# A change to a kernel

A Trainium2 kernel in raw Bass. Each change is traced through the code before it is run; then its result is given, and at the end why.

## The inputs

From the reference program:

~~~python
D_MODEL = 1024
BATCH = 1
SEQ = 512
DEPTH = 2
N_META = 16
NORM_EPS = 1e-6
SSM_D_INNER = 2 * D_MODEL
SSM_HEAD_DIM = 64
SSM_HEADS = SSM_D_INNER // SSM_HEAD_DIM
SSM_GROUPS = 4
SSM_HEADS_PER_GROUP = SSM_HEADS // SSM_GROUPS
SSM_STATE = 128
SSM_CONV = 4
SSM_CHUNK = 256
SSM_CONV_DIM = SSM_D_INNER + 2 * SSM_GROUPS * SSM_STATE
SSM_IN_DIM = SSM_D_INNER + SSM_CONV_DIM + SSM_HEADS
SB_HEAD_DIM = 64
SB_HEADS = D_MODEL // SB_HEAD_DIM
SB_WIDTH = SB_HEADS * SB_HEAD_DIM
SB_Q_BLOCK = 128
D_FF = 256 * ((8 * D_MODEL // 3 + 255) // 256)
FFN_CONV = 3
CHUNK = 64
LEFT_CHUNKS = 8
BAND = LEFT_CHUNKS + 1
ATTN_HEAD_DIM = 64
ATTN_HEADS = D_MODEL // ATTN_HEAD_DIM
MAX_REL = 256
DN_HEAD_DIM = 128
DN_HEADS = D_MODEL // DN_HEAD_DIM
DN_WIDTH = DN_HEADS * DN_HEAD_DIM
CONV_K = 4
D_FF_2 = 4 * D_MODEL
EPS = 1e-6
N_MIXERS = 2
N_ATTN_LAYERS = (DEPTH + 1) // 2
N_DN_LAYERS = DEPTH // 2
_drawn_inputs = setup_inputs
def setup_inputs(seed=0):
    out = dict(first_inputs(seed))
    for name, value in second_inputs(seed + 1).items():
        if name != "x":
            out[name + "_2"] = value
    return out
def setup_inputs(seed=0):
    import zlib
    import numpy as np
    out = dict(_drawn_inputs(seed))
    spreads = {}
    factors = {'kv_norm': 4.79,
     'sb_norm': 8.0,
     'ffn_norm': 2.884,
     'ffn_conv_b': 2.796,
     'attn_norm_2': 8.0,
     'attn_rel_bias_2': 4.111,
     'dn_norm_2': 3.619,
     'dn_head_norm_2': 6.276,
     'mlp_norm_2': 3.118,
     'final_norm_2': 2.872}
    for name, (base, spread) in spreads.items():
        noise = np.random.default_rng([zlib.crc32(name.encode()), seed]).standard_normal(out[name].shape)
        drawn = base * np.exp(spread * noise) if base else spread * noise
        out[name] = jnp.asarray(drawn.astype(out[name].dtype))
    for name, factor in factors.items():
        out[name] = (out[name] * factor).astype(out[name].dtype)
    return out
~~~

## The kernel

This version passes the check below. Parts that the changes do not touch are left out, as marked.

~~~python
from contextlib import ExitStack
import concourse.bass as bass
from concourse import mybir
F32 = mybir.dt.float32
F32R = mybir.dt.float32r
ACT = mybir.ActivationFunctionType
ALU = mybir.AluOpType
AX = mybir.AxisListType.X
P = 128
D = 1024
KT = D // P
META = 16
# ... lines 13 to 65 left out
LBLK = [(128 * i, min(P, LA - 128 * i), LA - 128 * i) for i in range(5)]
LOFF = [0, 528, 928, 1200, 1344]
LT_IN = SEQ + 4
LPK = 1360
LBANK = [[(0, 0, 0, 256), (1, 0, 256, 272)], [(2, 0, 128, 400)], [(3, 0, 256, 272)],
         [(3, 272, 384, 144)], [(3, 416, 512, 16)]]
SBANK = [[(0, 0, 0, 416), (1, 400, 416, 112)], [(1, 0, 128, 400)], [(2, 0, 256, 272)],
         [(2, 272, 384, 144)], [(2, 416, 512, 16)]]
def build_program(nc, slabs, params, x_in, rel_in, consts_in, out):
    ctx = ExitStack()
    with ctx:
        sems = {}
        def S(name):
            if name not in sems:
                sems[name] = ctx.enter_context(nc.semaphore(name))
            return sems[name]
# ... lines 82 to 94 left out
        xl, _ = place("x_lo", [P, KT, LA], F32R)
# ... lines 96 to 101 left out
        X, X0 = place("mix_x", [P, 16, LA])
        B, B0 = place("mix_b", [P, 5, D])
# ... lines 104 to 118 left out
        neg_ones = cst[:, P:2 * P]
        neg_tri = cst[:, 2 * P:3 * P]
# ... lines 121 to 129 left out
        ps = ctx.enter_context(nc.psum_tensor("ps", [P, 8, 512], F32))
# ... lines 131 to 141 left out
        def col(name, k=0, rows=slice(0, P)):
            return par[rows, PARAM_AT[name] + k:PARAM_AT[name] + k + 1]
# ... lines 144 to 180 left out
        def gemm(pe, name, hi, lo, T, blocks=KT, ready=None, between=None, norm=None):
            s0, t0, kgs = SLAB0[name], TILE0[name], KGS[name]
            def body(j, i):
                slot, kg = (s0 + j) % RING, j % kgs
                tslot = (t0 + j // kgs) % 2
                pe.wait_ge(S("w_lo"), s0 + j + 1 + 4 * i)
# ... lines 187 to 216 left out
        def blocks_pe(pe, s, bank, hi, lo, b0, b1, k0, start, stop, T=LA):
# ... lines 218 to 226 left out
        def gemm_lead(pe, name, hi, lo, k, ready, T):
            s0, t0 = SLAB0[name], TILE0[name]
            def part(j, b0, b1):
                for b in range(b0, b1):
                    if j == 0:
                        pe.wait_ge(ready[0], ready[1] + b + 1)
                    mm = blocks_pe(pe, s0 + j, 2 * ((t0 + j) % 2), hi, lo, b, b + 1, b, b == 0, b == k - 1, T)
                return mm
            for j in range(2):
                pe.wait_ge(S("w_lo"), s0 + j + 1)
# ... lines 237 to 240 left out
            for j in range(2, KT):
                pe.wait_ge(S("w_lo"), s0 + j + 1)
# ... lines 243 to 276 left out
        def residual_dve(dve, name, T, split=None, join=False):
            s0, kgs = SLAB0[name], KGS[name]
            def lows(u):
                for kg in range(kgs):
                    s = s0 + u * kgs + kg
                    if s + AHEAD < N_SLABS:
                        slab_lo(dve, s)
            for u in range(KT):
                if not join:
                    lows(u)
                dve.wait_ge(S("slab_done"), s0 + (u + 1) * kgs)
# ... lines 288 to 309 left out
        def residual_act(act, name, T, n=None, split=None, join=False, first=0):
            s0, kgs = SLAB0[name], KGS[name]
            for u in range(KT):
                for kg in range(kgs):
                    s = s0 + u * kgs + kg
                    if s >= s0 + first and s + AHEAD < N_SLABS:
# ... lines 316 to 549 left out
        later_r = take("later", P, dt=F32R)
# ... lines 551 to 577 left out
        CB, BT, X_T, U = 0, 1, 2, 7
# ... lines 579 to 585 left out
        def packed(i, t):
            return LOFF[i] + t - LBLK[i][0]
# ... lines 588 to 603 left out
        def ssd_pe(pe):
# ... lines 605 to 611 left out
            def rows_to_tokens():
# ... lines 613 to 620 left out
                for i, (s0, n, _) in enumerate(LBLK):
                    pe.transpose(ps[0:n, 7, 32 * i:32 * i + 32], source_rows[:, s0:s0 + n], ident[R32, R32])
# ... lines 623 to 625 left out
            def bcast(hh):
# ... lines 627 to 629 left out
                pe.matmul(ps[:, b0, :], pick, a_two[:, 0:SEQ], start=True, stop=False, skip_group_check=True)
                mm = pe.matmul(ps[:, b0, :].rearrange("p (a t) -> p a t", a=4), sel_r[:],
                               later_r[:].rearrange("p (a t) -> p a t", a=1).to_broadcast((P, 4, P)),
                               start=False, stop=True, skip_group_check=True)
# ... lines 634 to 640 left out
            def prep(g, k):
# ... lines 642 to 644 left out
                if k == CB:
                    for s0, n, _ in LBLK[:4]:
                        mm = pe.matmul(ps[:, b, s0:s0 + P], bc_t[:, g, s0:s0 + P], bc_t[:, GROUPS + g, s0:s0 + P],
# ... lines 648 to 651 left out
                elif k < U:
                    s0, n, _ = LBLK[k - X_T]
                    for f in range(4):
                        mm = pe.transpose(ps[0:n, b, P * f:P * f + P], X[:, 4 * g + f, s0:s0 + n], ident[:])
# ... lines 656 to 660 left out
            def y_pair(p):
# ... lines 662 to 668 left out
                for i in range(4):
                    for po, d, hh in both:
                        pe.matmul(ps[po:po + 64, Y_BANK, P * i:P * i + P], x_tok[:, g % 2, i, d:d + 64],
                                  dec[:, hh % 4, P * i:P * i + P], start=True, stop=True, skip_group_check=True)
                for po, d, hh in both:
                    pe.matmul(ps[po:po + 64, Y_BANK + 1, 0:META], x_tok[:, g % 2, 3, d:d + 64], ext[:, hh, :],
                              start=True, stop=False, skip_group_check=True)
                for po, d, hh in both:
                    pe.matmul(ps[po:po + 64, Y_BANK + 1, 0:META], x_tok[0:META, g % 2, 4, d:d + 64], corner[0:META, hh, :],
                              start=False, stop=True, skip_group_check=True)
                if p % 4 == 0:
                    pe.wait_ge(S("ssd_prep_taken"), PREPS * (g + 1))
                for c in range(3):
                    t0, n = CHUNK[c + 1]
                    mm = pe.matmul(ps[:, Y_BANK + 1, META + t0 - P:META + t0 - P + n], st_t[:, g % 2, c, f:f + P],
                                   bc_t[:, GROUPS + g, t0:t0 + n], start=True, stop=True, skip_group_check=True)
# ... lines 685 to 756 left out
        def ssd_act(act):
# ... lines 758 to 769 left out
            conv_stage_act(act, "xs", 8, "ssd_conv_b", 32, LA, lambda k: tile_of(X, k, LA))
# ... lines 771 to 809 left out
            def group_hi(g, f):
                t = 4 * g + f
                act.wait_ge(S("hg_full"), t + 1)
                act.activation(hg_hi[:, t, :], X[:, t, :], ACT.Copy).then_inc(S("hg_hi"), 1)
            def take_prep(g, k):
# ... lines 815 to 820 left out
                elif k < U:
                    n = LBLK[k - X_T][1]
# ... lines 823 to 826 left out
            def square_y(g, f):
# ... lines 828 to 833 left out
                act.activation(sqb[:] if f else gsq[g % 2][:], X[:, t, :], ACT.Square).then_inc(S("ssd_gsq"), 1)
            for j in range(XT):
                if j:
                    slab_hi(act, Z0 + j)
                if j == 2:
# ... lines 839 to 841 left out
                    for rows, k in ((R32, 0), (R_LO, SSM_HEADS), (R_NONE, 0)):
                        act.activation(pick_r[rows, :], ident[rows, k:k + SSM_HEADS], ACT.Copy)
# ... lines 844 to 900 left out
        def ssd_dve(dve):
# ... lines 902 to 985 left out
            def take_y(p):
# ... lines 987 to 990 left out
                dve.scalar_tensor_tensor(X[:, p, :], X[:, p, :], skip, y[:, 0:LA], ALU.mult, ALU.add)
                dve.tensor_tensor(into[:, p % 2, :], ps[:, Y_BANK + 1, META:META + LA - P], into[:, p % 2, :], ALU.mult)\
                   .then_inc(S("ssd_y_taken"), 1)
            def add_into(p):
                dve.wait_ge(S("ssd_y_taken"), p + 1)
                dve.tensor_tensor(X[:, p, P:LA], X[:, p, P:LA], into[:, p % 2, :], ALU.add).then_inc(S("ssd_gated"), 1)
            def gate_y(p):
# ... lines 998 to 1000 left out
                dve.tensor_tensor(X[:, p, :], X[:, p, :], z_t[:, p, :], ALU.mult).then_inc(S("ssd_gated"), 1)
            def group_full(g, f):
                t = 4 * g + f
                dve.wait_ge(S("ssd_grs"), g + 1)
                dve.scalar_tensor_tensor(X[:, t, :], X[:, t, :], col("ssd_gate_norm", t), rstd[:], ALU.mult,
                                         ALU.mult).then_inc(S("hg_full"), 1)
            def group_lo(g, f):
                t = 4 * g + f
                dve.wait_ge(S("hg_hi"), t + 1)
                dve.tensor_tensor(hg_lo[:, t, :], X[:, t, :], hg_hi[:, t, :].bitcast(F32),
# ... lines 1011 to 1118 left out
        sp_t = take("softplus", 2, LPK)
        sw_t = take("weights", 2, LPK)
        sp_lo = sb("sb_softplus_lo", 2, LPK, dt=F32R, at=PAD_AT)
        sp_hi0 = sb("sb_softplus_hi0", LBLK[0][2], dt=F32R, at=SQB_AT)
        sp_hi1 = sb("sb_softplus_hi1", LOFF[4] - LOFF[1], dt=F32R, at=CST_AT + 4 * 4 * P)
        tri_r = sb("sb_tri", P, dt=F32R, at=SQA_AT + 4 * LBLK[1][2])
        SP_SPLIT = ((sp_hi1[:, LOFF[2] - LOFF[1]:LOFF[4] - LOFF[1]], LOFF[2], LOFF[4], 0),
                    (sp_hi1[:, 0:LOFF[2] - LOFF[1]], LOFF[1], LOFF[2], 1),
                    (sp_hi0[:, 416:LOFF[1]], 416, LOFF[1], 1),
                    (sp_hi0[:, 0:416], 0, 416, 2))
        run_t = {1: sb("sb_run1", LBLK[1][2], at=SQA_AT), 2: sb("sb_run2", LBLK[2][2], at=RVAR_AT),
                 3: sb("sb_run3", LBLK[3][2], at=RVAR_AT + 4 * LBLK[2][2])}
        q_swap = sb("sb_q_swap", LA - P, at=CST_AT + 4 * 12 * P)
        o_hi = sb("o_hi", KT, LA, dt=F32R, at=X0)
        o_lo = sb("o_lo", KT, LA, dt=F32R, at=X0 + KT * LA * 4)
        SB_PARTS = [((4, 3, 2), ((4, 2, 416, 512, 16), (3, 2, 272, 384, 144), (2, 2, 0, 256, 272)),
                     ((P, 2, 0, LOFF[2], 416), (META, 2, 416, LOFF[4], 16)),
                     ((P, LOFF[2], LOFF[4]), (META, LOFF[4], LPK))),
                    ((1,), ((1, 1, 0, 128, 400), (0, 1, 400, 416, 112)),
                     ((P, 1, 0, LOFF[1], 400), (P, 1, 400, 416, 112)), ((P, 416, LOFF[2]),)),
                    ((0,), ((0, 0, 0, 0, 416),), ((P, 0, 0, 0, 416),), ((P, 0, 416),))]
        NH = 16
        SV, TV0 = SLAB0["vq"], TILE0["vq"]
        def sb_base(hh):
            return 2 + 3 * (hh % 2)
        def k_swap(f):
            c = P * ((f + 4) % KT)
            return B[:, 0:2, c:c + P]
        def v_tile(f):
            return TV0 + 3 * f
        def q_tile(f):
            return TV0 + 3 * f + (1 if f < 2 else 2)
        def vt_tile(f):
            return TV0 + 3 * f + (2 if f < 2 else 1)
        def vt_bank(f):
            return 0 if f else 4
        V_BANK, Q_BANK = (2, 6), (0, 0)
        O_PIECES = ((0, 0, 0, 256), (1, 0, 256, 272))
        def sb_pe(pe):
            gemm(pe, "k", xh, xl, LA, ready=(S("x_lo"), 16), norm=2)
            def v_half(f, half, bank):
                s = SV + 2 * f
                if half == 0:
                    pe.wait_ge(S("w_lo"), s + 1)
                    if f == 0:
                        pe.wait_ge(S("tile_taken"), v_tile(0) + 1)
                    elif f > 1:
                        pe.wait_ge(S("tile_taken"), 2 + v_tile(f))
                mm = blocks_pe(pe, s, bank, xh, xl, 4 * half, 4 * half + 4, 4 * half, half == 0, half == 1)
                if half:
                    mm.then_inc(S("slab_done"), 1)
            def q_half(f, half, bank):
                s = SV + 2 * f + 1
                if half == 0:
                    pe.wait_ge(S("w_lo"), s + 1)
                    if f == 0:
                        pe.wait_ge(S("tile_taken"), q_tile(0) + 1)
                    else:
                        pe.wait_ge(S("tile_taken"), 2 + q_tile(f))
                    pe.wait_ge(S("x_lo"), 32)
                mm = blocks_pe(pe, s, bank, mh, ml, 4 * half, 4 * half + 4, 4 * half, half == 0, half == 1)
                if half:
                    mm.then_inc(S("slab_done"), 1)
            def v_transposes(f):
                pe.wait_ge(S("tile_taken"), 2 + v_tile(f) + 1)
                for i, (s0, n, _) in enumerate(LBLK):
                    mm = pe.transpose(ps[0:n, vt_bank(f) + i // 4, P * (i % 4):P * (i % 4) + P], X[:, 15, s0:s0 + n], ident[:])
                mm.then_inc(S("sb_vt"), 1)
            def logits(hh):
                f, po, b0 = hh // 2, 64 * (hh % 2), sb_base(hh)
                pe.wait_ge(S("tile_taken"), 2 + (vt_tile(0) if hh == 0 else v_tile(1) if hh == 1 else q_tile(f)) + 1)
                if hh >= 2:
                    pe.wait_ge(S("sb_o"), hh - 1)
                if hh % 2 == 0:
                    pe.wait_ge(S("swapped"), 64 * (f + 1))
                own, other = slice(po, po + 64), slice(64 - po, P - po)
                def block(i, piece, start):
                    s0, n, _ = LBLK[i]
                    bk, c, t, m = SBANK[i][piece]
                    if i in (1, 2):
# ... lines 1199 to 1205 stand in the diff
                block(0, 0, True)
                pe.wait_ge(S("sb_block4"), hh + 1)
                block(2, 0, False).then_inc(S("sb_logits"), 1)
                pe.wait_ge(S("block1"), hh + 1)
                block(0, 1, False).then_inc(S("sb_logits"), 1)
            def subtract_sums(hh):
                b0 = sb_base(hh)
                for k, (_, pieces, _, _) in enumerate(SB_PARTS):
                    pe.wait_ge(S("sb_masked"), 3 * hh + k + 1)
# ... lines 1215 to 1235 stand in the diff
                po, b0 = 64 * (hh % 2), sb_base(hh)
                pe.wait_ge(S("sb_min"), 3 * hh + 3)
# ... lines 1238 to 1249 stand in the diff
                s, t = SLAB0[f"sb_out{r}"] + u // 2, TILE0[f"sb_out{r}"] + u
                if u % 2 == 0:
                    pe.wait_ge(S("w_lo"), s + 1)
                pe.wait_ge(S("tile_taken"), t + (2 if all_taken else 1))
                mm = blocks_pe(pe, s, bank, o_hi[:, :, LA - LT_IN:LA], o_lo[:, :, LA - LT_IN:LA], 4 * (u % 2), 4 * (u % 2) + 4,
                               4 * r, True, True, LT_IN)
                mm.then_inc(S("slab_done") if u % 2 else S("sb_even"), 1)
            def filler(hh, half):
                if hh < 12:
                    (q_half if hh % 2 else v_half)(hh // 2 + 2, half, 0)
                else:
                    out_tile(0, 2 * (hh - 12) + half, 0, True)
            for half in range(2):
                v_half(0, half, V_BANK[0])
            for half in range(2):
                q_half(0, half, Q_BANK[0])
            v_transposes(0)
            for half in range(2):
                v_half(1, half, V_BANK[1])
            logits(0)
            for half in range(2):
                q_half(1, half, Q_BANK[1])
            logits(1)
            pe.wait_ge(S("tile_taken"), 2 + q_tile(1) + 1)
            v_transposes(1)
            pe.wait_ge(S("sb_tri"), 1)
            for hh in range(NH):
                subtract_sums(hh)
                filler(hh, 0)
                values(hh)
                filler(hh, 1)
                if hh + 2 < NH:
                    logits(hh + 2)
                if hh < 12 and hh % 2 == 0:
                    v_transposes(hh // 2 + 2)
            pe.wait_ge(S("sb_o"), NH)
            for u in range(KT):
                out_tile(1, u, 2 * ((TILE0["sb_out1"] + u) % 2), u == 0)
        def sb_act(act):
            stats_act(act, 2, LA)
            for j in range(KT):
                slab_hi(act, SLAB0["k"] + j)
                if j == 0:
                    act.wait_ge(S("slab_done"), SLAB0["k"])
                sem, v = after_residual(2, j)
                act.wait_ge(sem, v)
                act.activation(mh[:, j, :], h[:, j, :], ACT.Copy, scale=col("sb_norm", j)).then_inc(S("x_hi"), 1)
            for j in range(4):
                slab_hi(act, SV + j)
            act.preload_act_table_set("natural_log_exp_and_others")
            def softplus_parts(hh):
                b0, w = sb_base(hh), sw_t[:, hh % 2, :]
                act.wait_ge(S("sb_logits"), 2 * hh + 2)
                if hh >= 2:
                    act.wait_ge(S("sb_values"), hh - 1)
                for _, _, spans, _ in SB_PARTS:
                    for n, bk, c, o, m in spans:
                        op = act.activation(w[0:n, o:o + m], ps[0:n, b0 + bk, c:c + m], ACT.Abs)
                op.then_inc(S("sb_abs"), 1)
                act.wait_ge(S("sb_abs"), hh + 1)
                act.activation(w[:, 0:LOFF[4]], w[:, 0:LOFF[4]], ACT.Exp, scale=-1.0)
                act.activation(w[0:META, LOFF[4]:LPK], w[0:META, LOFF[4]:LPK], ACT.Exp, scale=-1.0).then_inc(S("sb_e"), 1)
                act.wait_ge(S("sb_e"), hh + 1)
                for _, _, _, parts in SB_PARTS:
                    for n, o, e in parts:
                        op = act.activation(w[0:n, o:e], w[0:n, o:e], ACT.Ln, bias=1.0)
                    op.then_inc(S("sb_ln"), 1)
            def weights(hh):
                w = sw_t[:, hh % 2, :]
                for k, (_, _, _, parts) in enumerate(SB_PARTS):
                    act.wait_ge(S("sb_min"), 3 * hh + k + 1)
                    for n, o, e in parts:
                        op = act.activation(w[0:n, o:e], w[0:n, o:e], ACT.Exp)
                    op.then_inc(S("sb_exp"), 1)
            def softplus_hi(hh):
                if hh:
                    act.wait_ge(S("sb_sums"), 3 * hh)
                for k in range(3):
                    act.wait_ge(S("sb_masked"), 3 * hh + k + 1)
                    for high, o, e, part in SP_SPLIT:
                        if part == k:
                            op = act.activation(high, sp_t[:, hh % 2, o:e], ACT.Copy)
                    op.then_inc(S("sb_sp_hi"), 1)
            def out_hi(hh):
                po, b0 = 64 * (hh % 2), sb_base(hh)
                act.wait_ge(S("sb_values"), hh + 1)
                for bk, c, l0, m in O_PIECES:
# ... lines 1337 to 1342 stand in the diff
                if hh + 1 < NH:
                    softplus_parts(hh + 1)
                weights(hh)
                slab_hi(act, SV + 4 + hh)
                out_hi(hh)
                if hh + 1 < NH:
                    softplus_hi(hh + 1)
            for u in range(KT):
                if u % 2 == 0:
                    slab_hi(act, SLAB0["sb_out1"] + u // 2)
                split_hi(act, 3, 4, u, "ffn_norm", LT_IN, KT)
                square(act, 3, u, LT_IN)
        def sb_dve(dve):
            stats_dve(dve, 2)
            for j in range(KT):
                slab_lo(dve, SLAB0["k"] + j)
                take_scaled(dve, "k", j, 0, X[:, j, :], LA)
                dve.wait_ge(S("x_hi"), KT * 3 + j + 1)
                dve.scalar_tensor_tensor(ml[:, j, :], h[:, j, :], col("sb_norm", j), mh[:, j, :].bitcast(F32),
                                         ALU.mult, ALU.subtract).then_inc(S("x_lo"), 1)
            def take_v(f, bank):
                dve.wait_ge(S("slab_done"), SV + 2 * f + 1)
                dve.tensor_tensor(cut(X[:, 15, :], LA), ps[:, bank:bank + 2, 0:264], cut(rstd[:], LA), ALU.mult)\
                   .then_inc(S("tile_taken"), 1)
            def take_q(f, bank):
                dve.wait_ge(S("slab_done"), SV + 2 * f + 2)
                dve.scalar_tensor_tensor(cut(X[:, 8 + f, :], LA), ps[:, bank:bank + 2, 0:264], 0.125, cut(rstd[:], LA),
                                         ALU.mult, ALU.mult).then_inc(S("tile_taken"), 1)
            def take_vt(f):
                b = vt_bank(f)
                dve.wait_ge(S("sb_vt"), f + 1)
                dve.tensor_copy(B[:, 0:4, P * f:P * f + P], ps[:, b, :].rearrange("p (a n) -> p a n", a=4))
                dve.tensor_copy(B[0:META, 4, P * f:P * f + P], ps[0:META, b + 1, 0:P]).then_inc(S("tile_taken"), 1)
            def softplus_sum(hh):
                b0, w, s = sb_base(hh), sw_t[:, hh % 2, :], sp_t[:, hh % 2, :]
                if hh >= 2:
                    dve.wait_ge(S("sb_sums"), 3 * (hh - 1))
                for k, (_, _, spans, _) in enumerate(SB_PARTS):
                    dve.wait_ge(S("sb_ln"), 3 * hh + k + 1)
                    for n, bk, c, o, m in spans:
                        op = dve.scalar_tensor_tensor(s[0:n, o:o + m], ps[0:n, b0 + bk, c:c + m], 0.0, w[0:n, o:o + m],
                                                      ALU.max, ALU.add)
                    op.then_inc(S("sb_softplus"), 1)
            def log_weights(hh):
                b0, w = sb_base(hh), sw_t[:, hh % 2, :]
                for k, (_, _, spans, _) in enumerate(SB_PARTS):
                    dve.wait_ge(S("sb_sums"), 3 * hh + k + 1)
                    for n, bk, c, o, m in spans:
                        op = dve.tensor_scalar(w[0:n, o:o + m], ps[0:n, b0 + bk, c:c + m], 0.0, None, ALU.min)
                    op.then_inc(S("sb_min"), 1)
            def softplus_lo(hh):
                for k in range(3):
                    dve.wait_ge(S("sb_sp_hi"), 3 * hh + k + 1)
                    if k < 2:
                        dve.wait_ge(S("sb_run"), 3 * hh + 2 + k)
                    for high, o, e, part in SP_SPLIT:
                        if part == k:
                            op = dve.tensor_tensor(sp_lo[:, hh % 2, o:e], sp_t[:, hh % 2, o:e], high.bitcast(F32), ALU.subtract)
                    op.then_inc(S("sb_sp_lo"), 1)
            def out_lo(hh):
                po, b0 = 64 * (hh % 2), sb_base(hh)
                dve.wait_ge(S("sb_o_hi"), hh + 1)
                for bk, c, l0, m in O_PIECES:
                    op = dve.tensor_tensor(o_lo[po:po + 64, hh // 2, l0:l0 + m], ps[po:po + 64, b0 + bk, c:c + m],
                                           o_hi[po:po + 64, hh // 2, l0:l0 + m].bitcast(F32), ALU.subtract)
                op.then_inc(S("sb_o"), 1)
            def add_out(r, u, bank):
                s, t = SLAB0[f"sb_out{r}"] + u // 2, TILE0[f"sb_out{r}"] + u
                if u % 2:
                    dve.wait_ge(S("slab_done"), s + 1)
                else:
                    dve.wait_ge(S("sb_even"), 4 * r + u // 2 + 1)
# ... lines 1415 to 1429 stand in the diff
            take_vt(1)
            for hh in range(NH):
                log_weights(hh)
                if hh + 1 < NH:
                    softplus_sum(hh + 1)
                slab_lo(dve, SV + 4 + hh)
                if hh >= 12:
                    add_out(0, 2 * (hh - 12), 0)
                out_lo(hh)
                if hh + 1 < NH:
                    softplus_lo(hh + 1)
                if hh >= 12:
                    add_out(0, 2 * (hh - 12) + 1, 0)
                elif hh % 2:
                    take_q(hh // 2 + 2, 0)
                else:
                    take_v(hh // 2 + 2, 0)
                    take_vt(hh // 2 + 2)
            for u in range(KT):
                if u % 2 == 0:
                    slab_lo(dve, SLAB0["sb_out1"] + u // 2)
                add_out(1, u, 2 * ((TILE0["sb_out1"] + u) % 2))
                if u >= 1:
                    split_lo(dve, 4, u - 1, "ffn_norm", LT_IN, KT)
            split_lo(dve, 4, KT - 1, "ffn_norm", LT_IN, KT)
        def sb_pool(pool):
            def keep_earlier(t, hh, ready, sem):
                for k, (blocks, _, _, _) in enumerate(SB_PARTS):
                    pool.wait_ge(ready, 3 * hh + k + 1)
                    for i in blocks:
                        n = LBLK[i][1]
                        v = t[0:n, hh % 2, LOFF[i]:LOFF[i] + n]
                        op = pool.affine_select(out=v, in_=v, compare_op=ALU.is_gt, fill=0.0, base=0,
                                                pattern=[[1, n]], channel_multiplier=-1)
                    op.then_inc(sem, 1)
            def running_sums(hh):
                if hh:
                    pool.wait_ge(S("sb_sums"), 3 * hh)
                for k, (blocks, _, _, _) in enumerate(SB_PARTS):
                    pool.wait_ge(S("sb_softplus"), 3 * hh + k + 1)
                    for i in blocks:
                        n, nl = LBLK[i][1:]
                        v = sp_t[0:n, hh % 2, LOFF[i]:LOFF[i] + n]
                        op = pool.affine_select(out=v, in_=v, compare_op=ALU.is_gt, fill=0.0, base=0,
                                                pattern=[[1, n]], channel_multiplier=-1)
                    op.then_inc(S("sb_masked"), 1)
                    for i in blocks:
                        if i in run_t:
                            n, nl = LBLK[i][1:]
                            own, sums = sp_t[:, hh % 2, LOFF[i]:LOFF[i] + nl], run_t[i]
                            earlier = sp_t[:, hh % 2, LOFF[4]:LPK] if i == 3 else run_t[i + 1][:]
                            pool.wait_ge(S("sb_masked"), 3 * hh + k + 1)
                            if i < 3:
                                pool.wait_ge(S("sb_run"), 3 * hh + 3 - i)
                            pool.tensor_copy(sums[:, 0:P], own[:, 0:P])
                            pool.tensor_tensor(sums[:, P:nl], own[:, P:nl], earlier, ALU.add).then_inc(S("sb_run"), 1)
            running_sums(0)
            for hh in range(NH):
                keep_earlier(sw_t, hh, S("sb_exp"), S("sb_w"))
                if hh + 1 < NH:
                    running_sums(hh + 1)
            stats_pool(pool, 3, LT_IN)
        def join_pe(pe):
            pe.wait_ge(S("sumsq"), 7 * 5)
            pe.matmul(ps[:, 4, :], ones[:, 0:P], sqa[:, 0:SEQ], start=True, stop=True)
            pe.wait_ge(S("join_sum"), KT - 1)
            pe.matmul(ps[:, 5, :], ones[:, 0:P], t1[:, 0, 0:SEQ], start=True, stop=True).then_inc(S("stat_ready"), 1)
        def join_dve(dve):
            v = rvar[:, 0:SEQ]
            dve.wait_ge(S("stat_ready"), 5)
            dve.tensor_scalar(v, ps[:, 4, :], EPS / D, EPS * EPS, ALU.mult, ALU.add).then_inc(S("join_var"), 1)
            dve.wait_ge(S("join_var"), 1)
            dve.scalar_tensor_tensor(v, ps[:, 5, :], 1.0 / D, v, ALU.mult, ALU.add).then_inc(S("join_var"), 1)
            stats_dve(dve, 4)
        def join_act(act):
            v = rvar[:, 0:SEQ]
            act.preload_act_table_set("natural_log_exp_and_others")
            act.wait_ge(S("join_var"), 2)
            act.activation(v, v, ACT.Ln).then_inc(S("stat_ln"), 1)
            act.wait_ge(S("stat_ln"), 5)
# ... lines 1510 to 1531 left out
        T_AT = [(3, 0), (4, 0), (5, 0), (4, 384)]
# ... lines 1533 to 1547 left out
        def rel_pe(pe):
# ... lines 1549 to 1563 left out
            def scores(hh):
                f, po = hh // 2, 64 * (hh % 2)
# ... lines 1566 to 1570 left out
                own, other = slice(po, po + 64), slice(64 - po, P - po)
                def block(i):
                    n, (bk, c) = P * (i + 1), S_AT[i]
                    if i in (1, 2):
                        q, k = rel_q[other, P * (i - 1):P * i], rel_k[other, 0:n]
                    else:
                        q, k = X[own, f, P * i:P * i + P], X[own, 8 + f, 0:n]
                    return pe.matmul(ps[:, bk, c:c + n], q, k, start=True, stop=True, skip_group_check=True)
# ... lines 1579 to 1583 left out
            def transposes(hh):
# ... lines 1585 to 1589 left out
                for j in range(4):
                    bk, c = T_AT[j]
                    for i in range(j, 4):
                        mm = pe.transpose(ps[:, bk, c + P * (i - j):c + P * (i - j + 1)],
                                          prob[:, hh % 2, POFF[i] + P * j:POFF[i] + P * j + P], ident[:])
                mm.then_inc(S("rel_t"), 1)
            def values(p):
# ... lines 1597 to 1602 left out
                for j in range(4):
                    n = SEQ - P * j
                    for z in range(2):
                        hh = 2 * p + z
                        mm = pe.matmul(ps[64 * z:64 * z + 64, O_BANK, P * j:SEQ], B[:, j, 64 * hh:64 * hh + 64],
                                       probT[:, z, TOFF[j]:TOFF[j] + n], start=j == 0, stop=j == 3, skip_group_check=True)
# ... lines 1609 to 1690 left out
        def rel_dve(dve):
            slab_lo(dve, SR)
            join_dve(dve)
            def take_unit(n):
# ... lines 1695 to 1697 left out
                if kind == 0:
                    op = dve.tensor_tensor(X[:, 8 + f, 0:SEQ], src, rstd[:, 0:SEQ], ALU.mult)
                elif kind == 1:
                    op = dve.scalar_tensor_tensor(X[:, f, 0:SEQ], src, 0.125, rstd[:, 0:SEQ], ALU.mult, ALU.mult)
# ... lines 1702 to 1706 left out
            def take_vt(f):
                dve.wait_ge(S("rel_vt"), f + 1)
                dve.tensor_copy(B[:, 0:4, P * f:P * f + P], ps[:, 3, :].rearrange("p (a n) -> p a n", a=4))\
                   .then_inc(S("rel_vt_taken"), 1)
            def maxima(hh):
# ... lines 1712 to 1714 left out
                for i in S_ORDER:
                    n, (bk, c) = P * (i + 1), S_AT[i]
# ... lines 1717 to 1720 left out
                    dve.tensor_tensor_reduce(prob[:, hh % 2, POFF[i]:POFF[i] + n], ps[:, bk, c:c + n],
# ... lines 1722 to 1734 left out
            def take_t(hh):
# ... lines 1736 to 1738 left out
                for j in range(1, 4):
                    n, (bk, c) = SEQ - P * j, T_AT[j]
                    op = dve.tensor_copy(probT[:, hh % 2, TOFF[j]:TOFF[j] + n], ps[:, bk, c:c + n])
# ... lines 1742 to 1838 left out
        def l2_square(act, u):
# ... lines 1840 to 1842 left out
            act.activation(l2_buf[u], X[:, l2_tile(u), 0:SEQ], ACT.Square).then_inc(S("l2_sq"), 1)
        row_buf = [zd_t[R8, 3 + k, 0:SEQ] for k in range(5)]
        ab_t, g_rows = sqb, rvar
        def kc(hh, c):
            return X[:, 8 + hh, P * c:P * c + P]
        HALF_P = P // 2
        DN_TOP, DN_LOW = slice(0, HALF_P), slice(HALF_P, P)
# ... lines 1850 to 1852 left out
        def dn_packed(t, q, rows=slice(0, P)):
            return t[rows, DN_CP * q:DN_CP * q + DN_CP, 0:HALF_P]
        def dn_packed_bank(bank, q, rows=slice(0, P)):
            return ps[rows, bank, HALF_P * DN_CP * q:HALF_P * DN_CP * (q + 1)].rearrange("p (a b) -> p a b", b=HALF_P)
# ... lines 1857 to 1861 left out
        def dn_pe(pe):
# ... lines 1863 to 1869 left out
            def after_z(j):
# ... lines 1871 to 1890 left out
                elif j == 6:
                    pe.wait_ge(S("dn_tok"), 2)
                    pe.wait_ge(S("l2_done"), 8)
                    to_tokens(lambda f: X[:, 8 + f, :], 0, *K_BANKS[0])
                elif j == 7:
                    pe.wait_ge(S("l2_ln"), 16)
                    for i in (1, 3, 2):
                        if i == 3:
                            pe.wait_ge(S("k_tokens"), 1)
                        to_tokens(lambda f: X[:, 8 + f, :], i, *K_BANKS[i])
# ... lines 1901 to 1910 left out
            for pr in range(DH // 2):
# ... lines 1912 to 1921 left out
                for z, hh, b0, w in both:
# ... lines 1923 to 1928 left out
                    for c in range(CH):
                        mm = pe.matmul(ps[:, b0 + 3, P * c:P * c + P], kc(hh, c), X[:, hh, P * c:P * c + P],
                                       start=True, stop=True)
                    mm.then_inc(S("dn_kk"), 1)
                def dn_turn(bank, c, a):
                    for r in (DN_TOP, DN_LOW):
                        mm = pe.matmul(ps[r, bank, HALF_P * c:HALF_P * c + HALF_P], a[r, c, 0:HALF_P], ident[r, r],
                                       start=True, stop=True, skip_group_check=True)
                    return mm
                def dn_block(bank, c, a, b):
                    for r in (DN_TOP, DN_LOW):
                        mm = pe.matmul(ps[r, bank, HALF_P * c:HALF_P * c + HALF_P], a[r, c, 0:HALF_P], b[r, c, 0:HALF_P],
                                       start=True, stop=True, skip_group_check=True)
# ... lines 1942 to 1975 left out
                for z, hh, b0, w in both:
                    for q in range(DN_PARTS):
                        pe.wait_ge(S("dn_xm"), 24 * pr + 20 + 2 * z + DN_STEP * (q + 1))
                        for c in range(DN_CP * q, DN_CP * q + DN_CP):
                            mm = pe.matmul(ps[DN_LOW, b0 + 2 * q, HALF_P * c:HALF_P * c + HALF_P], w[LT][DN_TOP, c, HALF_P:P], w[XM][DN_TOP, c, 0:HALF_P],
                                           start=True, stop=True, skip_group_check=True)
                        mm.then_inc(S("dn_pw"), DN_STEP)
                for z, hh, b0, w in both:
                    for q in range(DN_PARTS):
                        pe.wait_ge(S("dn_w"), 24 * pr + 20 + 2 * z + DN_STEP * (q + 1))
                        for c in range(DN_CP * q, DN_CP * q + DN_CP):
                            mm = pe.matmul(ps[DN_TOP, b0 + 1 + 2 * q, HALF_P * c:HALF_P * c + HALF_P], w[DM][DN_LOW, c, 0:HALF_P], w[XTM][DN_LOW, c, 0:HALF_P],
                                           start=True, stop=True, skip_group_check=True)
                        mm.then_inc(S("dn_px"), DN_STEP)
                for c in range(CH):
# ... lines 1991 to 1996 left out
                    for z, hh, b0, w in both:
# ... lines 1998 to 2003 left out
                        pe.matmul(ps[:, b0 + 1, 0:P], w[XTM][DN_TOP, c, :], src[DN_TOP, :], start=True, stop=False, skip_group_check=True)
                        pe.matmul(ps[DN_LOW, b0 + 1, 0:P], w[XTM][DN_LOW, c, 0:HALF_P], src[DN_LOW, :],
                                  start=False, stop=True, skip_group_check=True).then_inc(S("dn_vp"), 1)
# ... lines 2007 to 2018 left out
        def dn_act(act):
# ... lines 2020 to 2022 left out
            conv_stage_act(act, "dn_qk", 24, None, CONV0["dn_in"], SEQ, lambda k: tile_of(X, k, SEQ))
# ... lines 2024 to 2082 left out
            for pr in range(DH // 2):
# ... lines 2084 to 2104 left out
                for k in range(1, 7):
                    for z, hh, b0, w in both:
                        if k == 1:
                            act.wait_ge(S("dn_pm"), hh + 1)
                        rows = DN_LOW if k == 6 else slice(0, P)
                        for q in range(DN_PARTS):
                            act.wait_ge(S("dn_pw"), 28 * pr + 4 * k + 2 * z + DN_STEP * (q + 1))
                            act.activation(dn_packed(w[DM], q, rows), dn_packed_bank(b0 + 2 * q, q, rows), ACT.Copy)\
                               .then_inc(S("dn_w"), DN_STEP)
                    z = k % 2
                    if k in (2, 3):
                        for c in range(CH):
                            op = act.activation(buf[z][BV][:, c, :], B[:, c, P * (2 * pr + z):P * (2 * pr + z) + P], ACT.Copy,
# ... lines 2118 to 2134 left out
        def dn_dve(dve):
# ... lines 2136 to 2158 left out
            def l2_apply(g):
                for u in range(4 * g, 4 * g + 4):
                    t = l2_tile(u)
                    dve.wait_ge(S("l2_r"), u + 1)
                    dve.scalar_tensor_tensor(X[:, t, 0:SEQ], X[:, t, 0:SEQ], P ** -0.5 if t < 8 else 1.0,
# ... lines 2164 to 2169 left out
            for j in range(KT):
# ... lines 2171 to 2176 left out
                if 1 <= j <= 4:
                    take_tokens(B, j - 1, j - 1, 1, 2)
# ... lines 2179 to 2211 left out
            for pr in range(DH // 2):
                both = [(z, 2 * pr + z, 4 * z, buf[z]) for z in range(2)]
                for z, hh, b0, w in both:
                    dve.wait_ge(S("dn_bc"), hh + 1)
                    dve.tensor_tensor(w[KB][:].rearrange("p a b -> p (a b)"), X[:, 8 + hh, 0:SEQ], ps[:, b0 + 1, :],
# ... lines 2217 to 2242 left out
                def queries(z, hh, b0, w):
                    dve.wait_ge(S("dn_egc"), hh + 1)
                    q = w[QG][:].rearrange("p a b -> p (a b)")
                    dve.tensor_tensor(q, q, X[:, hh, 0:SEQ], ALU.mult)
# ... lines 2247 to 2293 left out
        def dn_pool(pool):
# ... lines 2295 to 2302 left out
            for u in range(N_EARLY, 16):
                if u >= NL2:
                    pool.wait_ge(S("l2_done"), u - NL2 + 1)
                pool.tensor_tensor(l2_buf[u % NL2], X[:, l2_tile(u), 0:SEQ], X[:, l2_tile(u), 0:SEQ], ALU.mult)\
# ... lines 2307 to 2358 left out
        def _(sp):
# ... lines 2360 to 2380 left out
            def swap_sb(f):
# ... lines 2382 to 2384 left out
                swap_halves(k_swap(f), X[:, f, P:3 * P].rearrange("p (a n) -> p a n", a=2), S("swapped"))
                swap_halves(q_swap[:], X[:, 8 + f, P:LA], S("swapped"))
            def swap_rel(f):
# ... lines 2388 to 2390 left out
                swap_halves(rel_k[:], X[:, 8 + f, 0:3 * P], S("swapped"))
                swap_halves(rel_q[:], X[:, f, P:3 * P], S("swapped"))
# ... lines 2393 to 2421 left out
        def _(pool):
# ... lines 2423 to 2425 left out
        def _(act):
# ... lines 2427 to 2433 left out
        def _(dve):
# ... lines 2435 to 2445 left out
        def _(pe):
# ... lines 2447 to 2462 left out
def host_arrays(np, a):
# ... lines 2464 to 2509 left out
    params = np.concatenate([values[n] for n, _ in PARAM_COLS], axis=1)
# ... lines 2511 to 2536 left out
~~~

## The check

Each version is built for the chip and then run in the instruction-level simulator with its race detector on. The run must end, and the outputs must be finite and agree with the reference within bounds. A version can fail by a data race, a semaphore race, a deadlock, NaN or inf, wrong values, a read of memory that it has not written, or a refusal by the build. The simulator fills memory that was never written with NaN and refuses most reads of bytes that still belong to an earlier tile.

## Change 1, to the kernel above

~~~diff
--- before.py
+++ after.py
@@ -1199,7 +1199,9 @@
                         k, q = k_swap(f)[other, i - 1, :], q_swap[other, t - P:t - P + m]
                     else:
                         k, q = X[own, f, s0:s0 + n], X[own, 8 + f, t:t + m]
-                    return pe.matmul(ps[0:n, b0 + bk, c:c + m], k, q, start=start, stop=True, skip_group_check=True)
+                    if i == 4:
+                        k = X[own, f:f + 2, :].rearrange("p a t -> p (a t)")[:, s0:s0 + P]
+                    return pe.matmul(ps[:, b0 + bk, c:c + m], k, q, start=start, stop=True, skip_group_check=True)
                 block(3, 0, True)
                 block(1, 0, True).then_inc(S("block1"), 1)
                 block(4, 0, False).then_inc(S("sb_block4"), 1)
@@ -1215,21 +1217,20 @@
                     pe.wait_ge(S("sb_run"), 3 * hh + (2 if k == 0 else 3))
                     pe.wait_ge(S("sb_sp_lo"), 3 * hh + k + 1)
                     for i, bk, c, t, m in pieces:
-                        n = LBLK[i][1]
                         p = packed(i, t)
                         if i == 4:
-                            mm = pe.matmul(ps[0:n, b0 + bk, c:c + m], neg_tri[0:n, 0:n], sp_t[0:n, hh % 2, p:p + m],
+                            mm = pe.matmul(ps[:, b0 + bk, c:c + m], neg_tri, sp_t[:, hh % 2, p:p + m],
                                            start=False, stop=True, skip_group_check=True)
                         else:
                             high = sp_hi1[:, p - LOFF[1]:p - LOFF[1] + m] if i else sp_hi0[:, p:p + m]
                             for v in (high, sp_lo[:, hh % 2, p:p + m]):
-                                mm = pe.matmul(ps[0:n, b0 + bk, c:c + m], tri_r[:], v,
+                                mm = pe.matmul(ps[:, b0 + bk, c:c + m], tri_r[:], v,
                                                start=False, stop=True, skip_group_check=True)
                         if i < 4:
-                            sj, nj, _ = LBLK[i + 1]
+                            sj = LBLK[i + 1][0]
                             a = max(t, sj)
-                            later = run_t[i + 1][:, a - sj:t + m - sj] if i < 3 else sp_t[0:nj, hh % 2, packed(4, a):LPK]
-                            mm = pe.matmul(ps[0:n, b0 + bk, c + a - t:c + m], neg_ones[0:nj, 0:n], later,
+                            later = run_t[i + 1][:, a - sj:t + m - sj] if i < 3 else sp_t[:, hh % 2, packed(4, a):LPK]
+                            mm = pe.matmul(ps[:, b0 + bk, c + a - t:c + m], neg_ones, later,
                                            start=False, stop=True, skip_group_check=True)
                     mm.then_inc(S("sb_sums"), 1)
             def values(hh):
@@ -1238,12 +1239,12 @@
                 for k, (blocks, _, _, _) in enumerate(SB_PARTS):
                     pe.wait_ge(S("sb_w"), 3 * hh + k + 1)
                     for i in blocks:
-                        s0, n, _ = LBLK[i]
+                        s0 = LBLK[i][0]
                         for bk, c, l0, m in O_PIECES:
                             t = max(l0, s0)
                             if t < l0 + m:
-                                mm = pe.matmul(ps[po:po + 64, b0 + bk, c + t - l0:c + m], B[0:n, i, 64 * hh:64 * hh + 64],
-                                               sw_t[0:n, hh % 2, packed(i, t):packed(i, t) + l0 + m - t],
+                                mm = pe.matmul(ps[po:po + 64, b0 + bk, c + t - l0:c + m], B[:, i, 64 * hh:64 * hh + 64],
+                                               sw_t[:, hh % 2, packed(i, t):packed(i, t) + l0 + m - t],
                                                start=(bk, i) in ((1, 4), (0, 1)), stop=i == 0, skip_group_check=True)
                 mm.then_inc(S("sb_values"), 1)
             def out_tile(r, u, bank, all_taken):
@@ -1337,6 +1338,7 @@
                     op = act.activation(o_hi[po:po + 64, hh // 2, l0:l0 + m], ps[po:po + 64, b0 + bk, c:c + m], ACT.Copy)
                 op.then_inc(S("sb_o_hi"), 1)
             act.activation(tri_r[:], neg_tri, ACT.Copy).then_inc(S("sb_tri"), 1)
+            act.wait_ge(S("sb_zero"), 1)
             softplus_parts(0)
             softplus_hi(0)
             for hh in range(NH):
@@ -1415,15 +1417,17 @@
                 dve.tensor_tensor(cut(hv(u, LT_IN), LT_IN), ps[:, bank:bank + 2, 0:LT_IN // 2], cut(hv(u, LT_IN), LT_IN),
                                   ALU.add).then_inc(S("tile_taken"), 1)
             slab_lo(dve, SV)
+            for rows in (sp_t[:, :, LOFF[4]:LPK], sw_t[:, :, LOFF[4]:LPK], B[:, 4, :]):
+                op = dve.memset(rows, 0.0)
+            op.then_inc(S("sb_zero"), 1)
             slab_lo(dve, SV + 1)
             take_v(0, V_BANK[0])
             slab_lo(dve, SV + 2)
             take_q(0, Q_BANK[0])
+            dve.wait_ge(S("sb_zero"), 1)
             take_vt(0)
-            dve.memset(sp_t[:, :, LOFF[4]:LPK], 0.0).then_inc(S("sb_zero"), 1)
             slab_lo(dve, SV + 3)
             take_v(1, V_BANK[1])
-            dve.wait_ge(S("sb_zero"), 1)
             softplus_sum(0)
             take_q(1, Q_BANK[1])
             softplus_lo(0)
~~~

### Trace

1. The diff in order.
   - `block`: block 4's stationary `k` becomes 128 columns of `X[own, f:f+2, :]` flattened, and the output becomes `ps[:, b0 + bk, ...]`.
   - `subtract_sums`: `neg_tri`, `neg_ones`, `sp_t` and the PSUM rows go from `n`/`nj` to all 128.
   - `values`: `B[:, i, ...]` and `sw_t[:, ...]` over 128 partitions.
   - `sb_act`: a new `act.wait_ge(S("sb_zero"), 1)` before `softplus_parts(0)`.
   - `sb_dve`: three memsets (`sp_t` and `sw_t` tails, `B[:, 4, :]`) after `slab_lo(dve, SV)`, one increment of `sb_zero`, with the wait moved before `take_vt(0)`.

2. Geometry. `LOFF` and `LT_IN` fit LA = 528, so `LBLK` is (0,128,528), (128,128,400), (256,128,272), (384,128,144), (512,16,16). Only block 4 has n = 16. The widening changes nothing for i = 0 to 3 except the `later` operand and the rows of `neg_ones` at i = 3, where nj = 16.

3. Block 4's stationary operand. `[:, s0:s0 + P]` is columns 512:640 of a 1056-column row: tile f columns 512..527, then tile f+1 columns 0..111. The steps of a and t merge (528 and 1), partitions come from dim 0, and the slice is in bounds. For f = 0, tile 1 was written by `take_scaled(dve, "k", j, 0, X[:, j, :], LA)`, and `logits(0)` waits for `tile_taken` past `vt_tile(0)`, after every k tile. For f = 3 it is tile 4, likewise written.

4. Is tile f+1 overwritten meanwhile? `o_hi` lies at `X0`, over tiles 0..7. `out_hi(hh)` writes tile hh//2 after `sb_values` hh + 1. Heads 6 and 7 read tile 4, while `out_hi(8)` is the first writer there, and it needs `values(8)`, issued after `logits(7)` on PE; matmuls complete in program order. No overlap.

5. The last trip, f = 7. Here f + 1 = 8, which is `o_lo` tile 0 by then. `take_q(0)` wrote X tile 8, then `out_lo(0)` and `out_lo(1)` wrote rows 0:64 and 64:128, columns 0..527 by `O_PIECES`. `logits(14)` waits `sb_o` >= 13 and `logits(15)` >= 14, so both heads' writes have landed. The bytes are finite low parts. `o_lo` tile 0 has no later writer in this stage; `out_tile(0, ...)` only reads it.

6. Where do the extra products go? Block 4 is `(2, 416, 512, 16)`: bank b0 + 2, columns 416..431, now rows 16..127 as well. The readers are `((P, 2, 0, LOFF[2], 416), (META, 2, 416, LOFF[4], 16))`: 128 rows stop at column 415, and columns 416..431 are read on 16 rows only, in the Abs, in `softplus_sum` and in `log_weights`. The stray rows are never read out.

7. Written bits. `block(3, 0, True)` starts bank b0 + 2 over 128 rows, clearing all four quadrants; block 4 follows with `start=False` into columns 416..431, whose bits are clear, so it overwrites. Block 2 takes columns 0..271. The PSUM page of the Trainium skill says the clear covers the whole bank on the quadrants the matmul writes, so the wider output is covered. The later `neg_tri` matmul adds onto all 128 rows with bits set, consistently.

8. Could wider rows collide with another engine in the bank? Block 3 already writes all quadrants of this bank just before, under the same waits. In `subtract_sums`, k = 0 also writes all rows for blocks 3 and 2; DVE's earlier read of the bank precedes `sb_softplus`, then Pool's `sb_masked`, on which PE waits. `log_weights` waits `sb_sums`. No new bank user appears.

9. Contraction over 128 rows of `sp_t[:, hh % 2, 1344:1360]`. Rows 16..127 are zeroed in both slots. Later writers: `softplus_sum` with n = META, and `affine_select` on `sp_t[0:n, ...]` with n = 16. Zeros persist, so finite rows of `neg_tri` and `neg_ones` add nothing. `sp_hi1` starts at column 4P of `cst`, clear of columns P:3P. Output rows 0..15 still use columns 0..15 of `neg_tri`.

10. `values` at i = 4: `sw_t[:, hh % 2, 1344:1360]` and `B[:, 4, 64*hh:64*hh+64]`. For `sw_t`, Abs, Exp, Ln, min, final Exp and `keep_earlier` all address 0:META there, and the full-row Exp stops at `LOFF[4]`. Rows 16..127 stay zero. For `B`, `take_vt` writes `B[0:META, 4, ...]`, and the swap writes `B[:, 0:2, ...]` only. 0 × 0 adds nothing, with the first values matmul still starting bank b0 + 1 on the same output rows.

11. Order of the zeros. Only the third memset increments. The PSUM page states VectorE's queue is strict FIFO and an engine-attached increment fires on completion, so the increment follows the two before it. ACT waits for it before its first `w` write at `softplus_parts(0)`. DVE waits before `take_vt(0)`, hence before `softplus_sum(0)` as well. PE reads `sp_t` after `sb_masked`, `sw_t` after `sb_w`, and `B` after `tile_taken` from `take_vt`; all lie downstream of that wait. For hh = 15 the chain is the same.

12. Does the new ACT wait stall? Before it ACT has done `slab_hi` for SV..SV+3 and `tri_r`. DVE's memset needs the k takes and `slab_lo(dve, SV)`, none of which depends on ACT past this point. One increment, two waits of 1: no deadlock and no ambiguous increment.

13. Are the memsets too early for older tenants? They now run after the last k take, which waited for the k slabs on PE. The printed users between that point and `take_vt(0)` touch, among others, `xh`, `xl`, `mh`, `ml`, X, PSUM, `B[:, 0:2]` and `q_swap`. `X[:, 15]` receives v, outside all three regions. The lines placing `take("softplus")`, and the SSD-stage users of B, are left out; nothing printed shows a live reader there, and the k projection depends on that stage's output.

14. Legality: fp32 operands with fp32 as before, matching partition bases for k and q (`own`), 128 stationary columns, and memsets into SBUF. Nothing to refuse.

15. Weighing. The riskiest access is tile 8 as f = 7's filler, closed by `pe.wait_ge(S("sb_o"), hh - 1)`; the padded rows are closed by the memsets and the 0:META writers. The remaining doubt is an unseen tenant of the earlier memset regions. The forecast is a pass.

Verdict before the run: it passes the check (chance of passing: 84 in 100).

### Result

The version read memory that it had not written, or went out of bounds.

~~~text
RuntimeError: Attempt to read data for sbuf tensor mix_x_57 (id: 14) accessed memory that's potentially conflicting with
  - o_lo_109 (line 90, 
~~~

## Trying a fix

The message, cut after its first conflicting name, says that a read through `mix_x` (`X`) met bytes now held by `o_lo`. `o_lo` starts at `X0 + KT * LA * 4`, which is `X` tile 8. Block 4's new slice `X[own, f:f + 2, :]`, columns 512 to 639, takes 16 columns of tile f and 112 of tile f + 1. At f = 7 that is tile 8, rewritten by `out_lo(0)` and `out_lo(1)` before `logits(14)`, which waits for `sb_o` at 13. Step 5 found these bytes finite, but their ownership had passed. For f below 7, tile f + 1 is still `k`, because `out_hi(2 * f + 2)` comes later. This repair keeps f = 7 inside tile 7. No contiguous 128-column slice from 512 fits there, so only that block keeps its 16 rows.

~~~diff
--- before.py
+++ after.py
@@ -1200,7 +1200,8 @@
                     else:
                         k, q = X[own, f, s0:s0 + n], X[own, 8 + f, t:t + m]
-                    if i == 4:
+                    rows = n if i == 4 and f == KT - 1 else P
+                    if i == 4 and f < KT - 1:
                         k = X[own, f:f + 2, :].rearrange("p a t -> p (a t)")[:, s0:s0 + P]
-                    return pe.matmul(ps[:, b0 + bk, c:c + m], k, q, start=start, stop=True, skip_group_check=True)
+                    return pe.matmul(ps[0:rows, b0 + bk, c:c + m], k, q, start=start, stop=True, skip_group_check=True)
                 block(3, 0, True)
                 block(1, 0, True).then_inc(S("block1"), 1)
~~~

Heads 14 and 15 no longer read tile 8, and the other heads read only live `k` tiles. For f = 7, rows 16 to 127 of columns 416 to 431 are not written by block 4. The later `neg_tri` matmul adds zero products there, over older finite data or by overwriting where the bit is clear, and those rows are never read out. The remaining risk is a fault in the simulator's later steps that this refusal hid, since all heads before 14 appear to have run. Chance of passing: 88 in 100.

The patched version passed the check.

The pass bears out that the read of tile 8 was the refused one; the patched version was not run on a chip. The patch cures the fault and gives up the 128-row output of block 4 in heads 14 and 15. "all heads before 14 appear to have run" is false: `logits(14)` is issued before `subtract_sums(13)`. "adds zero products" guesses at the left-out fill of `neg_tri`; the rows stay unread either way.

## Why change 1 failed

The check refuses most reads through one tensor of bytes that another now holds. For block 4's keys the kernel before the change read only `X[own, f, s0:s0 + n]`, tile 7 at most.

On a chip the access is ordered and the extra stationary columns make only rows 16..127 of columns 416..431, which nothing printed reads. By the code, only the checker objects; a chip run was not run.

The trace in hindsight. Step 5 went wrong. It found the exact access, "`o_lo` tile 0 by then", and closed it with "The bytes are finite low parts". It tested order and finiteness, but not which tensor owns the bytes. The check's own text says that most reads of bytes that still belong to an earlier tile are refused, and `o_lo = sb("o_lo", KT, LA, dt=F32R, at=X0 + KT * LA * 4)` shows a separate tensor, so the answer was on the page. Step 15 repeated the slip by closing the riskiest access with `pe.wait_ge(S("sb_o"), hh - 1)`: that wait makes sure the new owner has written before the read, which is what brings the refusal about.

Step 4 is sound for f < 7, and the patched version keeps those reads. It also keeps the zeros of steps 9 to 11.

To carry over. When an operand is widened past its tile as don't-care filler, check on every trip, the last included, who owns the extra bytes and under which name, not only that they are finite, ordered and unused: this check refuses a read through `X` after `o_lo` has taken the bytes.
